# A change to a kernel

A Trainium2 kernel in raw Bass. Each change is traced through the code before it is run; then its result is given, and at the end why.

## The inputs

From the reference program:

~~~python
D_MODEL = 1024
BATCH = 1
SEQ = 512
DEPTH = 4
N_MIXERS = 4
EPS = 1e-6
CONV_WIDTH = 1024
CONV_K = 3
FOX_HEADS = 8
FOX_HEAD_DIM = 128
FOX_WIDTH = FOX_HEADS * FOX_HEAD_DIM
Q_BLOCK = 128
GDN_HEADS = 8
GDN_HEAD_DIM = 128
GDN_WIDTH = GDN_HEADS * GDN_HEAD_DIM
GDN_CONV_K = 4
GDN_CHUNK = 64
SWA_HEADS = 16
SWA_KV_HEADS = 4
SWA_GROUP = SWA_HEADS // SWA_KV_HEADS
SWA_HEAD_DIM = 64
SWA_WIDTH = SWA_HEADS * SWA_HEAD_DIM
SWA_KV_WIDTH = SWA_KV_HEADS * SWA_HEAD_DIM
WINDOW = 128
ROPE_THETA = 10000.0
N_CONV_LAYERS = (DEPTH + 3) // 4
N_FOX_LAYERS = (DEPTH + 2) // 4
N_GDN_LAYERS = (DEPTH + 1) // 4
N_SWA_LAYERS = DEPTH // 4
DEPTH_2 = 2
N_MIXERS_2 = 2
PLE_DIM = 256
D_FF = 4 * D_MODEL
HG_KDIM = 128
HG_HEADS = D_MODEL // HG_KDIM
HG_VDIM = D_MODEL // HG_HEADS
HG_QK = HG_HEADS * HG_KDIM
HG_V = HG_HEADS * HG_VDIM
HG_CHUNK = 64
N_HGRN = (DEPTH_2 + 1) // 2
MLA_HEADS = 16
MLA_Q_RANK = 384
MLA_KV_RANK = 256
MLA_NOPE = 128
MLA_ROPE = 64
MLA_V = 128
ROPE_BASE = 10000.0
def setup_inputs(seed=0):
    out = dict(first_inputs(seed))
    for name, value in second_inputs(seed + 1).items():
        if name != "x":
            out[name + "_2"] = value
    return out
def setup_inputs(seed=0):
    import zlib
    import numpy as np
    out = dict(_drawn_inputs(seed))
    spreads = {}
    factors = {'swa_sinks': 8.0, 'mla_q_norm_2': 5.824}
    for name, (base, spread) in spreads.items():
        noise = np.random.default_rng([zlib.crc32(name.encode()), seed]).standard_normal(out[name].shape)
        drawn = base * np.exp(spread * noise) if base else spread * noise
        out[name] = __import__('jax').numpy.asarray(drawn.astype(out[name].dtype))
    for name, factor in factors.items():
        out[name] = (out[name] * factor).astype(out[name].dtype)
    return out
~~~

## The kernel

This version passes the check below. Parts that the changes do not touch are left out, as marked.

~~~python
import math
from contextlib import ExitStack
import concourse.bass as bass
import numpy as np
from concourse import mybir
F32 = mybir.dt.float32
F32R = mybir.dt.float32r
I32 = mybir.dt.int32
ALU = mybir.AluOpType
ACT = mybir.ActivationFunctionType
AX = mybir.AxisListType
P = 128
S = 512
D = 1024
DT = D // P
EPS = 1e-6
NEG = -1.0e30
SLOTS = 4
AHEAD = SLOTS - 1
CH = 64
NCH = S // CH
H8 = 8
# ... lines 23 to 73 left out
def param_columns():
    at, cols = 0, {}
# ... lines 76 to 90 left out
FIRST_JOB = {}
N_JOBS = 0
for _name, _n in JOBS:
    FIRST_JOB[_name] = N_JOBS
# ... lines 95 to 102 left out
FIRST_SPLIT, _t = {}, 0
for _name, _n in SPLITS:
    FIRST_SPLIT[_name] = _t
# ... lines 106 to 117 left out
XSTEPS = ["load", "conv", "fox", "gdn", "swa", "final", "hg", "mlp0", "ple0", "mla", "mlp1", "ple1"]
X_DONE = {name: (k + 1) * DT for k, name in enumerate(XSTEPS)}
SUMMED = {"conv": "load", "fox": "conv_out", "gdn": "fox_out", "swa": "gdn_out", "hg": "swa_out", "final": "swa_squares",
          "hg_post": "hg_out", "mla_post": "mla_outb"}
SUMMED_BY = {phase: stage for stage, phase in SUMMED.items()}
RAW = {"conv": (4, "norm_w", 0), "fox": (2, "norm_w", DT), "gdn": (2, "norm_w", 2 * DT), "swa": (2, "norm_w", 3 * DT),
# ... lines 124 to 135 left out
        self.eng, self.sem, self.base, self.k = eng, sem, 0, 0
# ... lines 137 to 143 left out
        self.base, self.k, self.per = self.entry + i * per, 0, per
    def leave(self, trips):
        assert self.k == self.per, (self.k, self.per)
        self.base, self.k = self.entry + trips * self.per, 0
def at(buf, i, n=None):
    return buf[:, bass.ds(i, 1), :].rearrange("p a n -> p (a n)")
# ... lines 150 to 166 left out
        def sem(name):
            if name not in sems:
                sems[name] = ctx.enter_context(nc.semaphore(name))
            return sems[name]
        K = Names()
        K.nc, K.sem, K.cols, K.out, K.weights, K.x_t, K.p_t, K.masks = nc, sem, cols, out, weights, x_t, p_t, masks
        K.consts_in, K.params_in, K.positions, K.positions_2, K.sinks_in = consts, params, positions, positions_2, sinks
        K.const, K.const_r = both("const", [P, n_const])
        K.param = sb("param", [P, n_params])
        K.sinks = sb("sink_rows", [P, 16])
        K.hg_cols = sb("hg_columns", [P, 2 * DT])
        K.raw = sb("weights_raw", [P, SLOTS, D])
        K.w_hi = sb("weights_high", [P, SLOTS, D], F32R)
        K.w_lo = sb("weights_low", [P, SLOTS, D], F32R)
        K.X = sb("residual", [P, DT, S])
        K.M = sb("mixed", [P, DT, S])
        K.act_hi = sb("activations_high", [P, 2 * DT, S], F32R)
        K.act_lo = sb("activations_low", [P, 2 * DT, S], F32R)
        K.ident_r = sb("ident_r", [P, P], F32R)
        K.mask_r = sb("mask_r", [P, 2 * P], F32R)
        K.sel_r = sb("select_rows", [P, 2, P], F32R)
        K.sq = sb("squares", [P, 2, S])
        K.rstd, K.rstd_r = both("rstd", [P, S])
        K.root, K.root_r = both("root", [P, S])
        K.y, K.y_r = both("to_split", [P, 2, S])
        K.work = sb("work", [P, WORK])
        K.ps = [ctx.enter_context(nc.psum_tensor(f"bank{k}", [P, S], F32)) for k in range(8)]
        K.job_sems = dict(raw=[sem(f"raw_full{k}") for k in range(SLOTS)], high=sem("weights_high_ready"),
                          low=sem("weights_low_ready"), done=sem("jobs_done"),
                          bank=[sem(f"bank_free{k}") for k in range(SLOTS)])
# ... lines 197 to 199 left out
        K.c = c
        K.col = lambda name, j: K.param[:, cols[name] + j:cols[name] + j + 1]
# ... lines 202 to 260 left out
            e.eng, e.K, e.steps = dve, K, Chain(dve, sem("vector_steps"))
            for k in range(SLOTS):
                dve.sem_inc(K.job_sems["bank"][k], 1)
# ... lines 264 to 266 left out
            dve.wait_ge(sem("x_ready"), X_DONE[stages[-1]])
            dve.sem_inc(sem("finished"), 1)
def weight_high(e, c, i=None):
    js, s, off = e.K.job_sems, c % SLOTS, 0 if i is None else i
    e.eng.wait_ge(js["raw"][s], off * 16 + 16 * (c // SLOTS + 1))
    if c >= SLOTS:
        e.eng.wait_ge(js["done"], off * SLOTS + c - SLOTS + 1)
    e.K.nc.scalar.activation(e.K.w_hi[:, s, :], e.K.raw[:, s, :], ACT.Copy).then_inc(js["high"], 1)
def weight_low(e, c, i=None):
    K, s, off = e.K, c % SLOTS, 0 if i is None else i
# ... lines 277 to 287 left out
def job_wait(e, c, i=None):
    off = 0 if i is None else i
    e.eng.wait_ge(e.K.job_sems["done"], off * SLOTS + c + 1)
def bank_of(e, c):
    return e.K.ps[c % SLOTS]
def release(e, c):
    e.eng.sem_inc(e.K.job_sems["bank"][c % SLOTS], 1)
# ... lines 295 to 303 left out
    K, s = e.K, c % SLOTS
# ... lines 305 to 318 left out
    e.eng.wait_ge(e.K.sem("split_done"), FIRST_SPLIT[stage] + n)
def split_high(e, stage, k, tile, src):
    e.eng.wait_ge(e.K.sem("y_done"), FIRST_SPLIT[stage] + k + 1)
# ... lines 322 to 325 left out
                                ALU.subtract).then_inc(e.K.sem("split_done"), 1)
STAT_BANK = 7
def stat_scalar(e, stage, source, ready):
    K, (n, feats) = e.K, STAT_SIZE[stage]
# ... lines 330 to 339 left out
    K = e.K
# ... lines 341 to 343 left out
    K, (n, _) = e.K, STAT_SIZE[stage]
# ... lines 345 to 360 left out
def inverse_root(e, out, tmp, src, bias=None):
    e.steps.step(e.K.nc.scalar.activation(tmp, src, ACT.Ln, bias=e.K.c("eps") if bias is None else bias))
    e.steps.wait()
    return e.K.nc.scalar.activation(out, tmp, ACT.Exp, scale=-0.5)
def root_scalar(e, stage):
    K, (n, _) = e.K, STAT_SIZE[stage]
# ... lines 367 to 375 left out
def norm_split_vector(e, stage, split, source, weight, col0, n, tile0=0, free_after=None):
    K = e.K
# ... lines 378 to 382 left out
                e.eng.wait_ge(K.sem("split_done"), FIRST_SPLIT[split] + max(k - 1, 0))
            K.nc.vector.scalar_tensor_tensor(K.y[:, k % 2, :], source[:, k, :], K.col(weight, col0 + k), K.rstd[:, :],
                                             ALU.mult, ALU.mult).then_inc(K.sem("y_done"), 1)
        if k:
            split_low(e, split, k - 1, tile0 + k - 1, K.y[:, (k - 1) % 2, :])
def norm_split_parts(e, split, n, tile0=0):
# ... lines 389 to 391 left out
def norm_split_scalar(e, split, n, tile0=0):
# ... lines 393 to 400 left out
    K = e.K
    e.eng.wait_ge(K.sem("split_high_done"), FIRST_SPLIT[stage + "_raw"] + k + 1)
    K.nc.vector.scalar_tensor_tensor(K.act_lo[:, k, :], K.X[:, k, :], raw_col(K, stage, k), K.act_hi[:, k, :].bitcast(F32),
                                     ALU.mult, ALU.subtract).then_inc(K.sem("split_done"), 1)
def raw_opening(e, stage, c, sum_at=1):
    K = e.K
# ... lines 407 to 419 left out
    K, (n, _) = e.K, STAT_SIZE[stage]
# ... lines 421 to 427 left out
def renorm_vector(e, stage, c, fix_at=4):
    K, v, order = e.K, e.K.nc.vector, list(RAW).index(stage)
    jobs, split = RAW[stage][0], stage + "_h"
    stat_vector(e, stage)
    for k in range(DT + 1):
        if k == fix_at:
            for r in range(jobs):
                e.eng.wait_ge(K.sem("opened"), OPENED[stage] + r + 1)
                bank = bank_of(e, c + r)[:, :]
                v.tensor_tensor(bank, bank, K.rstd[:, :], ALU.mult).then_inc(K.job_sems["done"], 1)
        if k < DT:
            if k < EARLY:
                e.eng.wait_ge(K.sem("raw_used"), order * EARLY + k + 1)
            else:
                e.eng.wait_ge(K.sem("opened"), OPENED[stage] + jobs)
            e.eng.wait_ge(K.sem("split_done"), FIRST_SPLIT[split] + max(k - 1, 0))
            v.scalar_tensor_tensor(K.y[:, k % 2, :], K.X[:, k, :], raw_col(K, stage, k), K.rstd[:, :], ALU.mult, ALU.mult) \
                .then_inc(K.sem("y_done"), 1)
        if k:
            split_low(e, split, k - 1, k - 1, K.y[:, (k - 1) % 2, :])
        yield
# ... lines 449 to 453 left out
    e.eng.wait_ge(e.K.sem("x_ready"), X_DONE[XSTEPS[XSTEPS.index(stage) - 1]] - DT + k + 1)
# ... lines 455 to 464 left out
def out_pe(e, phase, split, tiles=B_TILES, skip=0):
    c0 = FIRST_JOB[phase]
# ... lines 467 to 475 left out
        c0 = FIRST_JOB[phase]
        self.e, self.c0, self.split, self.n = e, c0, split, n
# ... lines 478 to 490 left out
def ahead_act(e, phase, done=0):
    c0 = FIRST_JOB[phase]
    if SUMMED_BY.get(phase) in RAW:
# ... lines 494 to 505 left out
    K, n, first = e.K, i * SLOTS + r, FIRST_SQUARE[stage]
# ... lines 507 to 511 left out
        e.eng.wait_ge(K.sem("x_ready"), n + X_DONE[step] - DT + 1)
# ... lines 513 to 516 left out
def add_square(e, stage, i, r):
    K, n, first = e.K, i * SLOTS + r, FIRST_SQUARE[stage]
    e.eng.wait_ge(K.sem("square_ready"), n + first + 1)
    e.eng.wait_ge(K.sem("square_used"), n + first)
    K.nc.vector.tensor_tensor(K.root[:, :], K.root[:, :], K.sq[:, (first + r) % 2, :], ALU.add) \
        .then_inc(K.sem("square_used"), 1)
def out_residual_dve(e, phase):
    K, c0, v, stage = e.K, FIRST_JOB[phase], e.K.nc.vector, SUMMED_BY[phase]
# ... lines 525 to 533 left out
        e.eng.sem_inc(K.sem("x_ready"), 1)
# ... lines 535 to 544 left out
    e.eng.sem_inc(K.sem("y_done"), DT)
def conv_pe(e):
    c0 = FIRST_JOB["conv"]
# ... lines 548 to 559 left out
    K, b, c0 = e.K, conv_buffers(e.K), FIRST_JOB["conv"]
# ... lines 561 to 601 left out
        e.eng.wait_ge(K.sem("y_done"), i + FIRST_SPLIT["conv_y"] + 1)
        K.nc.scalar.activation(at(K.act_hi, i + DT), K.y[:, 0, :], ACT.Copy).then_inc(K.sem("split_high_done"), 1)
    ahead_act(e, "conv_out", 1)
def conv_dve(e):
    K, b, c0, v = e.K, conv_buffers(e.K), FIRST_JOB["conv"], e.K.nc.vector
# ... lines 607 to 621 left out
    e.eng.sem_inc(K.sem("x_ready"), DT)
    e.eng.sem_inc(K.sem("y_done"), DT)
# ... lines 624 to 632 left out
    v.tensor_copy(K.mask_r[:, :], K.M[:, 0, 0:2 * P]).then_inc(K.sem("masks_ready"), 1)
# ... lines 634 to 637 left out
    with e.eng.Fori(0, DT) as i:
        e.steps.enter(i, 6)
        e.steps.wait()
        e.eng.wait_ge(K.sem("split_done"), i + FIRST_SPLIT["conv_y"])
        e.steps.step(v.tensor_copy(b.taps, K.param[:, bass.ds(i * 3 + K.cols["conv_w_conv"], 3)]))
        job_wait(e, c0 + 2, i)
# ... lines 644 to 658 left out
        v.tensor_tensor(K.y[:, 0, :], b.t, b.z, ALU.mult).then_inc(K.sem("y_done"), 1)
        split = FIRST_SPLIT["conv_y"]
        e.eng.wait_ge(K.sem("split_high_done"), i + split + 1)
        v.tensor_tensor(at(K.act_lo, i + DT), K.y[:, 0, :], at(K.act_hi, i + DT).bitcast(F32),
                        ALU.subtract).then_inc(K.sem("split_done"), 1)
        e.steps.leave(DT)
    out_residual_dve(e, "conv_out")
def evacuated(e, c, i=None):
    off = 0 if i is None else i
    e.eng.wait_ge(e.K.job_sems["bank"][c % SLOTS], off + c // SLOTS + 2)
# ... lines 669 to 677 left out
def y_pair_scalar(e, split, i):
    e.eng.wait_ge(e.K.sem("y_done"), i + FIRST_SPLIT[split] + 1)
    e.K.nc.scalar.activation(at(e.K.act_hi, i + DT), e.K.y[:, 0, :], ACT.Copy).then_inc(e.K.sem("split_high_done"), 1)
def y_pair_vector(e, split, i):
    e.eng.wait_ge(e.K.sem("split_high_done"), i + FIRST_SPLIT[split] + 1)
    e.K.nc.vector.tensor_tensor(at(e.K.act_lo, i + DT), e.K.y[:, 0, :], at(e.K.act_hi, i + DT).bitcast(F32),
                                ALU.subtract).then_inc(e.K.sem("split_done"), 1)
def fox_buffers(K):
    b = Names()
    (b.q, b.k, b.v, b.z, b.neg_c, b.x, b.e, b.sel, b.v_tok, b.p, b.pt, b.mx, b.nmax, b.sum, b.rec, b.mask, b.lowest) = carve(
        K, (S,), (S,), (S,), (S,), (S,), (S,), (S,), (P,), (QT, P), (2, S), (QT, S), (QT,), (QT,), (QT,), (QT,), (S,), (1,))
# ... lines 689 to 693 left out
def fox_pe(e):
    K, b, nc, c0 = e.K, fox_buffers(e.K), e.K.nc, FIRST_JOB["fox"]
# ... lines 696 to 701 left out
    def head(i, more):
        fill = all_parts(*[job_parts(e, c0 + 3 + r, i) for r in range(4 if more else 1)])
        if not more:
            fill = all_parts(fill, begun.chunks())
        evacuated(e, c0 + 2, i)
        e.eng.wait_ge(K.sem("fox_t_used"), i * 5 + 1)
        settle(e)
        for t in range(QT):
            ins = nc.tensor.transpose(tb[:, t * P:(t + 1) * P], b.v[:, t * P:(t + 1) * P], K.c("ident"))
        ins.then_inc(K.sem("fox_t_ready"), 1)
        evacuated(e, c0, i)
        evacuated(e, c0 + 1, i)
        e.eng.wait_ge(K.sem("fox_sel"), i + 1)
        def scores(q):
            bank, n = K.ps[4 + q % 2], (q + 1) * P
            e.eng.wait_ge(K.sem("fox_s_used"), i * QT + q + 1)
            settle(e)
            nc.tensor.matmul(bank[:, 0:n], b.q[:, q * P:n], b.k[:, 0:n], start=True, stop=False)
            nc.tensor.matmul(bank[:, 0:n], b.pick, b.rows[:, 0:n], start=False, stop=True) \
                .then_inc(K.sem("fox_s_ready"), 1)
        def transposed(q):
            e.eng.wait_ge(K.sem("fox_p_ready"), i * QT + q + 1)
            e.eng.wait_ge(K.sem("fox_t_used"), i * 5 + q + 2)
            settle(e)
            for t in range(q + 1):
                ins = nc.tensor.transpose(tb[:, t * P:(t + 1) * P], b.p[:, q % 2, t * P:(t + 1) * P], K.c("ident"))
            ins.then_inc(K.sem("fox_t_ready"), 1)
        for step, q, parts in ((scores, 0, 1), (scores, 1, 4), (transposed, 0, 2), (scores, 2, 3), (transposed, 1, 2),
                               (scores, 3, 4), (transposed, 2, 4), (transposed, 3, 2)):
            step(q)
            take(fill, parts)
        e.eng.wait_ge(K.sem("fox_t_used"), i * 5 + 6)
        e.eng.wait_ge(K.sem("fox_o_used"), i + 1)
        settle(e)
        for t in range(QT):
            ins = nc.tensor.matmul(K.ps[OUT_BANK][:, t * P:S], b.v_tok[:, t, :], b.pt[:, t, t * P:S],
                                   start=t == 0, stop=t == QT - 1)
        ins.then_inc(K.sem("fox_o_ready"), 1)
        take(fill, 10)
# ... lines 741 to 745 left out
def fox_act(e):
    K, b, nc, c0, cf = e.K, fox_buffers(e.K), e.K.nc, FIRST_JOB["fox"], FIRST_JOB["fox_f"]
# ... lines 748 to 756 left out
    def head(i, more):
        for r in range(3):
            job_wait(e, c0 + r, i)
            nc.scalar.activation((b.q, b.k, b.v)[r], bank_of(e, c0 + r)[:, :], ACT.Copy,
                                 scale=P ** -0.5 if r == 0 else 1.0).then_inc(K.job_sems["bank"][(c0 + r) % SLOTS], 1)
        weight_high(e, c0 + 3 + AHEAD, i)
        for q in range(QT):
            e.eng.wait_ge(K.sem("fox_nmax"), i * QT + q + 1)
            if q >= 2:
                e.eng.wait_ge(K.sem("fox_t_ready"), i * 5 + q)
            nc.scalar.activation(b.p[:, q % 2, 0:(q + 1) * P], K.ps[4 + q % 2][:, 0:(q + 1) * P], ACT.Exp,
                                 bias=b.nmax[:, q:q + 1], accum_out=b.sum[:, q:q + 1]).then_inc(K.sem("fox_e"), 1)
            if more and q >= 2:
                weight_high(e, c0 + q + 2 + AHEAD, i)
        job_wait(e, c0 + 3, i)
        nc.scalar.activation(b.z, bank_of(e, c0 + 3)[:, :], ACT.Silu).then_inc(K.job_sems["bank"][(c0 + 3) % SLOTS], 1)
        if not more:
            weight_high(e, FIRST_JOB["fox_out"] + AHEAD)
        y_pair_scalar(e, "fox_y", i)
        if more:
            weight_high(e, c0 + 6 + AHEAD, i)
# ... lines 778 to 781 left out
def fox_dve(e):
    K, b, nc, c0, cf, st = e.K, fox_buffers(e.K), e.K.nc, FIRST_JOB["fox"], FIRST_JOB["fox_f"], e.steps
# ... lines 784 to 786 left out
    job_wait(e, cf)
# ... lines 788 to 814 left out
    with e.eng.Fori(0, H8) as i:
# ... lines 816 to 818 left out
        v.tensor_copy(b.v_tok, tb[:, :].rearrange("p (a b) -> p a b", a=QT)).then_inc(K.sem("fox_t_used"), 1)
        def top(q):
# ... lines 821 to 826 left out
            v.tensor_scalar(b.nmax[:, q:q + 1], b.mx[:, q:q + 1], -1.0, None, ALU.mult).then_inc(K.sem("fox_nmax"), 1)
# ... lines 828 to 843 left out
        e.eng.wait_ge(K.sem("split_done"), i + FIRST_SPLIT["fox_y"])
        v.tensor_tensor(K.y[:, 0, :], K.ps[OUT_BANK][:, :], b.z, ALU.mult).then_inc(K.sem("y_done"), 1)
# ... lines 846 to 876 left out
def job_with_waits(e, c, i, tiles, split, skip=0):
    parts = job_parts(e, c, i, tiles)
    for k in range(len(tiles)):
        split_wait(e, split, k + 1 + skip)
        next(parts)
def opening(e, c, split, tiles=A_TILES):
    pair = [job_parts(e, c + r, None, tiles) for r in range(2)]
    for k in range(len(tiles)):
        split_wait(e, split, k + 1)
        for parts in pair:
            next(parts)
def job_parts(e, c, i=None, tiles=A_TILES, signal=None):
    K, s, dst = e.K, c % SLOTS, bank_of(e, c)[:, :]
    job_start(e, c, i, 1)
    for k, t in enumerate(tiles):
# ... lines 892 to 897 left out
        if k == len(tiles) - 1:
            ins.then_inc(K.sem(signal) if signal else K.job_sems["done"], 1)
        yield ins
def take(parts, n):
    for _ in range(n):
        next(parts, None)
# ... lines 904 to 906 left out
GC = 128
NG = S // GC
# ... lines 909 to 923 left out
    b.qd, b.o, b.r, b.gates, b.tmp = (m[:, k * S:(k + 1) * S] for k in range(3, 8))
# ... lines 925 to 937 left out
def gdn_pe(e):
# ... lines 939 to 954 left out
    def norm_sum(part, j, c):
        e.eng.wait_ge(K.sem("gdn_square"), j * 2 + part + 1)
        mm(bank_of(e, c)[:, :], ones, b.t[:, part, :], start=True, stop=True).then_inc(K.sem("gdn_norm_sum"), 1)
# ... lines 958 to 962 left out
    def head(i, more):
# ... lines 964 to 1096 left out
def gdn_act(e):
# ... lines 1098 to 1105 left out
    def fetch(r, i=None):
        j, c = (0, c0 + r) if i is None else (i + 1, c0 + 4 + r)
        job_wait(e, c, i)
        act(b.u[:, r, 3:515], bank_of(e, c)[:, :], ACT.Copy).then_inc(K.sem("gdn_fetched"), 1)
# ... lines 1110 to 1112 left out
    def silu(part, i=None):
        j = 0 if i is None else i + 1
        e.eng.wait_ge(K.sem("gdn_conv"), j * 3 + part + 1)
        act(b.x[:, part, :], b.t[:, part, :], ACT.Silu).then_inc(K.sem("gdn_silu"), 1)
        e.eng.wait_ge(K.sem("gdn_silu"), j * 3 + part + 1)
        act(b.t[:, part, :], b.x[:, part, :], ACT.Square).then_inc(K.sem("gdn_square"), 1)
    def roots(i=None):
        j, c = (0, c0) if i is None else (i + 1, c0 + 4)
        nc.scalar.preload_act_table_set("natural_log_exp_and_others")
        for part in range(2):
            e.eng.wait_ge(K.sem("gdn_norm_sum"), j * 2 + part + 1)
            act(b.t[:, part, :], bank_of(e, c + part)[:, :], ACT.Ln, bias=K.c("eps")) \
                .then_inc(K.job_sems["bank"][(c + part) % SLOTS], 1)
# ... lines 1126 to 1128 left out
    def y_high(i):
        e.eng.wait_ge(K.sem("y_done"), i + FIRST_SPLIT["gdn_y"] + 1)
        act(at(K.act_hi, i + DT), b.o, ACT.Copy).then_inc(K.sem("split_high_done"), 1)
# ... lines 1132 to 1136 left out
    job_wait(e, cb)
# ... lines 1138 to 1146 left out
    act(b.eg[32:40, :], b.eg[32:40, :], ACT.Ln, bias=one[32:40, :]).then_inc(K.sem("gdn_ln"), 1)
# ... lines 1148 to 1152 left out
    act(b.eg[32:40, :], b.bg[32:40, :], ACT.Exp).then_inc(K.sem("gdn_eg"), 1)
# ... lines 1154 to 1161 left out
    def head(i, first, more):
# ... lines 1163 to 1166 left out
        for l in range(1, 6):
            ring.wait(f"w{l}", i)
            ring.read(f"w{l}", act(b.w, by_chunk(ring.bank(f"w{l}")[:, 0:NG * CH]), ACT.Copy))
            if l == 1:
                weight_high(e, c0 + 3 + AHEAD, i)
                job_wait(e, c0 + 3, i)
                act(b.z, bank_of(e, c0 + 3)[:, :], ACT.Copy).then_inc(K.job_sems["bank"][(c0 + 3) % SLOTS], 1)
# ... lines 1174 to 1178 left out
            if l == 3:
                e.eng.wait_ge(K.sem("gdn_conv"), i * 3 + 3)
                act(b.x[:, 2, :], b.t[:, 2, :], ACT.Silu).then_inc(K.sem("gdn_silu"), 1)
# ... lines 1182 to 1192 left out
        act(b.z, b.z, ACT.Silu).then_inc(K.sem("gdn_z"), 1)
# ... lines 1194 to 1199 left out
        if not first:
            e.eng.wait_ge(K.sem("split_done"), i + FIRST_SPLIT["gdn_y"])
        act(b.r, K.ps[7][:, :], ACT.Square, scale=P ** -0.5).then_inc(K.sem("gdn_o_square"), 1)
        act(b.o, K.ps[7][:, :], ACT.Copy, scale=K.col("gdn_norm_w", 0)).then_inc(K.sem("gdn_o_free"), 1)
# ... lines 1204 to 1216 left out
def gdn_pool(e):
    K, b, nc, c0 = e.K, gdn_buffers(e.K), e.K.nc, FIRST_JOB["gdn"]
    tt = nc.gpsimd.tensor_tensor
    def head(i, more):
        for r in range(4 if more else 2):
            weight_low(e, c0 + 3 + AHEAD + r, i)
        if not more:
            return
        e.eng.wait_ge(K.sem("gdn_o_rstd"), i + 1)
        e.eng.wait_ge(K.sem("gdn_o_free"), i + 2)
        tt(b.o, b.o, b.r, ALU.mult).then_inc(K.sem("gdn_scaled"), 1)
        e.eng.wait_ge(K.sem("gdn_z"), i + 1)
        e.eng.wait_ge(K.sem("gdn_scaled"), i + 1)
        tt(b.o, b.o, b.z, ALU.mult).then_inc(K.sem("y_done"), 1)
        e.eng.wait_ge(K.sem("split_high_done"), i + FIRST_SPLIT["gdn_y"] + 1)
        tt(at(K.act_lo, i + DT), b.o, at(K.act_hi, i + DT).bitcast(F32), ALU.subtract).then_inc(K.sem("split_done"), 1)
# ... lines 1233 to 1235 left out
def gdn_dve(e):
# ... lines 1237 to 1239 left out
    gates, tmp, gated = b.gates, b.tmp, slice(32, 40)
# ... lines 1241 to 1248 left out
    renorm = renorm_vector(e, "gdn", cb)
# ... lines 1250 to 1287 left out
    x, eg, g = b.r[gated, :], b.eg[gated, :], gates[gated, :]
    first = convolutions(0, (0, 1))
    job_wait(e, cb)
    step(v.tensor_scalar(x, bank_of(e, cb)[gated, :], K.col("gdn_dt_bias", 0)[gated, :], None, ALU.add))
    take(renorm, 1)
    v.scalar_tensor_tensor(eg, x, -1.0, x, ALU.mult, ALU.min).then_inc(K.sem("gdn_dt"), 1)
# ... lines 1294 to 1305 left out
    v.tensor_copy(b.bg[0:CH, :], gates[0:CH, :]).then_inc(K.sem("gdn_gates"), 1)
# ... lines 1307 to 1310 left out
    v.tensor_copy(b.tok, by_chunk(K.ps[4][:, 0:NG * CH])).then_inc(K.sem("gdn_tok_in"), 1)
# ... lines 1312 to 1328 left out
    def head(i, more):
# ... lines 1330 to 1429 left out
    last, split = H8 - 1, FIRST_SPLIT["gdn_y"] + H8
# ... lines 1431 to 1434 left out
    v.tensor_tensor(b.o, b.o, b.z, ALU.mult).then_inc(K.sem("y_done"), 1)
    e.eng.wait_ge(K.sem("split_high_done"), split)
    v.tensor_tensor(K.act_lo[:, last + DT, :], b.o, K.act_hi[:, last + DT, :].bitcast(F32),
                    ALU.subtract).then_inc(K.sem("split_done"), 1)
# ... lines 1439 to 1466 left out
def fetch_positions(e, source, n_before):
    e.eng.wait_ge(e.K.sem("position_room"), n_before + 1)
    e.eng.dma_start(e.K.root[:, :].bitcast(I32), source.broadcast_to([P, S])).then_inc(e.K.sem("position"), 16)
# ... lines 1470 to 1494 left out
def swa_pe(e):
# ... lines 1496 to 1526 left out
    for t in range(SWA_STEPS):
        p, trip, s = t // 4, t // 2, t % 2
        next_q, z = swa_jobs(t)
        more = next_q is not None
# ... lines 1531 to 1588 left out
def swa_act(e):
# ... lines 1590 to 1593 left out
    def evacuate(c, dst, func=ACT.Copy, scale=1.0):
        job_wait(e, c)
        act(dst, bank_of(e, c)[:, :], func, scale=scale).then_inc(K.job_sems["bank"][c % SLOTS], 1)
# ... lines 1597 to 1602 left out
    for t in range(SWA_STEPS):
# ... lines 1604 to 1609 left out
        for half in range(2):
            ph = (b.p0, b.p1)[half]
            e.eng.wait_ge(K.sem("swa_max"), t * 2 + half + 1)
            for q in range(QT):
                first, j = P if q == 0 else 0, 4 * half + q
                act(ph[:, q, first:256], swa_scores(ring, half, q, use), ACT.Exp, bias=b.nmax[:, j:j + 1],
                    accum_out=b.sum[:, j:j + 1]).then_inc(K.sem("swa_e"), 1)
# ... lines 1617 to 1630 left out
def swa_dve(e):
# ... lines 1632 to 1656 left out
    for t in range(SWA_STEPS):
# ... lines 1658 to 1696 left out
        evacuated(e, z)
        first = t + FIRST_SPLIT["swa_y"]
        e.eng.wait_ge(K.sem("split_done"), first)
        v.tensor_tensor(K.y[:, 0, :], ring.bank(o)[:, :], b.z, ALU.mult).then_inc(K.sem("y_done"), 1)
        e.eng.wait_ge(K.sem("y_done"), first + 1)
        e.eng.sem_inc(ring.free[ring.find(o)[1]], 1)
        y_pair_vector(e, "swa_y", t)
# ... lines 1704 to 1710 stand in the diff
    K = e.K
    K.nc.tensor.matmul(K.ps[FINAL_BANK][:, :], K.c("ones")[:, 0:P], hg_final(K).sum, start=True, stop=True) \
        .then_inc(K.sem("sum_ready"), 1)
def final_act(e):
# ... lines 1715 to 1733 stand in the diff
            m = at(K.M, i * SLOTS + r)
            src = bank_of(e, c0 + r)[:, :]
            ins = K.nc.vector.tensor_tensor(m, src, m, ALU.add) if add else K.nc.vector.tensor_copy(m, src)
            ins.then_inc(count, 1)
            e.eng.wait_ge(count, i * SLOTS + r + base + 1)
            release(e, c0 + r)
            if phase in SUMMED_BY:
                add_square(e, SUMMED_BY[phase], i, r)
def post_pe(e, step):
    stat_tensor(e, step + "_post")
def post_act(e, step):
    K = e.K
    stat_scalar(e, step + "_post", K.M, lambda k: e.eng.wait_ge(K.sem("m_ready"), M_DONE[step] - DT + k + 1))
def post_dve(e, step, weight, col0, split=None):
    K, v = e.K, e.K.nc.vector
    stat_vector(e, step + "_post")
    for k in range(DT + 1):
        if k < DT:
            e.steps.step(v.scalar_tensor_tensor(K.M[:, k, :], K.M[:, k, :], K.col(weight, col0 + k), K.rstd[:, :],
                                                ALU.mult, ALU.mult))
        if k:
            e.eng.wait_ge(e.steps.sem, e.steps.base + e.steps.k - (1 if k < DT else 0))
            v.tensor_tensor(K.X[:, k - 1, :], K.X[:, k - 1, :], K.M[:, k - 1, :], ALU.add).then_inc(K.sem("x_ready"), 1)
        if split and k > 1:
            split_low(e, split, k - 2, k - 2, K.X[:, k - 2, :])
    if split:
        split_low(e, split, DT - 1, DT - 1, K.X[:, DT - 1, :])
    e.eng.wait_ge(K.sem("x_ready"), X_DONE[step])
HG_USES = ["vt", "at0", "at1", "ke0", "ke1", "ks0", "ks1", "o_norm"]
# ... lines 1763 to 1771 stand in the diff
def hg_half(a, half):
    return a.rearrange("p (n h j) -> p n h j", h=2, j=CH)[:, :, half, :]
def hg_pe(e):
    K, b, nc, c0, mm = e.K, hg_buffers(e.K), e.K.nc, FIRST_JOB["hg"], e.K.nc.tensor.matmul
    ring = Ring(e, "hg_aux", (4, 5, 6), HG_USES)
    ident = K.c("ident")
    raw_opening(e, "hg", c0)
    final_pe(e)
    opening(e, c0 + 2, "hg_h")
    e.eng.wait_ge(K.sem("hg_begin"), 1)
    for r in range(4, 6):
        job(e, c0 + r)
    def head(i, jobs):
        fill = all_parts(*[job_parts(e, c0 + 6 + r, i) for r in range(jobs)])
        take(fill, 4)
        evacuated(e, c0 + 3, i)
# ... lines 1788 to 1792 left out
        e.eng.wait_ge(K.sem("hg_decayed"), i * 2 + 2)
# ... lines 1794 to 1820 left out
        for d in range(2):
# ... lines 1822 to 1825 left out
            for n in HG_ORDER[d][0:3]:
                ins = mm(block(ring.bank(f"ks{d}"), n), ke[:, n, :], b.v_tok[:, n, :], start=True, stop=True)
# ... lines 1828 to 1833 left out
        for n in range(NG):
            dst = block(O, n)
            mm(dst, b.v_tok[:, n, :], b.attn[:, n, :], start=True, stop=False)
            if n > 0:
                ins = mm(dst, b.st0[:, n, :], block(b.fd[:, 0, :], n), start=False, stop=n == NG - 1)
            if n < NG - 1:
                ins = mm(dst, b.st1[:, n, :], block(b.fd[:, 1, :], n), start=False, stop=True)
        ins.then_inc(K.sem("hg_o"), 1)
        take(fill, 3)
        e.eng.wait_ge(K.sem("hg_o_square"), i + 1)
        ring.claim("o_norm", i)
        ring.written(mm(ring.bank("o_norm")[:, :], K.c("ones")[:, 0:P], b.r, start=True, stop=True))
# ... lines 1846 to 1854 stand in the diff
def hg_act(e):
    K, b, nc, c0, act, st = e.K, hg_buffers(e.K), e.K.nc, FIRST_JOB["hg"], e.K.nc.scalar.activation, e.steps
    ring = Ring(e, "hg_aux", (4, 5, 6), HG_USES)
    weight_high(e, c0 + AHEAD)
    root_scalar(e, "hg")
    e.eng.wait_ge(K.sem("hg_lb_in"), 1)
# ... lines 1861 to 1868 stand in the diff
            e.eng.wait_ge(K.sem("hg_k_end"), i * 2 + 2)
        for d in range(2):
            job_wait(e, c + d, i)
            act(b.f[:, d, :], bank_of(e, c + d)[:, :], ACT.Sigmoid).then_inc(K.job_sems["bank"][(c + d) % SLOTS], 1)
    def logs(i=None):
        j = 0 if i is None else i + 1
        nc.scalar.preload_act_table_set("natural_log_exp_and_others")
        if i is not None:
            e.eng.wait_ge(K.sem("hg_decayed"), i * 2 + 2)
        for d in range(2):
            e.eng.wait_ge(K.sem("hg_f"), j * 2 + d + 1)
            act(b.eg[:, d, :], b.f[:, d, :], ACT.Ln).then_inc(K.sem("hg_log"), 1)
    def decays(i=None):
        j = 0 if i is None else i + 1
        for d in range(2):
            e.eng.wait_ge(K.sem("hg_cum"), j * 2 + d + 1)
            act(b.ki[:, d, :], b.g[:, d, :], ACT.Exp, scale=-1.0).then_inc(K.sem("hg_exp"), 1)
            act(b.eg[:, d, :], b.g[:, d, :], ACT.Exp).then_inc(K.sem("hg_exp"), 1)
# ... lines 1887 to 1891 left out
    def evacuate(r, dst, scale, i=None):
        c = c0 + r if i is None else c0 + 4 + r
        job_wait(e, c, i)
        act(dst, bank_of(e, c)[:, :], ACT.Copy, scale=scale).then_inc(K.job_sems["bank"][c % SLOTS], 1)
    def head(i, more, jobs):
        if more:
# ... lines 1898 to 1903 stand in the diff
        if more:
            decays(i)
# ... lines 1906 to 1911 stand in the diff
            weight_high(e, c0 + 8 + AHEAD, i)
        ring.wait("o_norm", i)
        ring.read("o_norm", act(b.r, ring.bank("o_norm")[:, :], ACT.Ln, bias=K.c("eps")))
        ring.wait_read("o_norm", i)
        act(b.r, b.r, ACT.Exp, scale=-0.5).then_inc(K.sem("hg_o_rstd"), 1)
        if more:
# ... lines 1918 to 1929 stand in the diff
    to_ends()
    evacuate(3, b.v, 1.0)
    weight_high(e, c0 + 4 + AHEAD)
    weight_high(e, c0 + 5 + AHEAD)
    with e.eng.Fori(0, H8 - 1) as i:
# ... lines 1935 to 1947 stand in the diff
def hg_dve(e):
    K, b, nc, c0, st, v = e.K, hg_buffers(e.K), e.K.nc, FIRST_JOB["hg"], e.steps, e.K.nc.vector
    ring = Ring(e, "hg_aux", (4, 5, 6), HG_USES)
    def step(ins):
        st.step(ins)
        st.wait()
    rows = K.param[:, K.cols["hg_lb_logits_2"]:K.cols["hg_lb_logits_2"] + 3 * DT].rearrange("p (a t) -> p a t", a=3)
# ... lines 1955 to 1961 stand in the diff
    step(v.reciprocal(b.t8, b.t8))
# ... lines 1963 to 1970 stand in the diff
        step(v.tensor_copy(b.hp[:, 1:2], b.one_lb[:, bass.ds(j, 1)]))
        for d in range(2):
            f = b.f[:, d, :]
            evacuated(e, c + d, i)
            step(v.tensor_scalar(f, f, b.hp[:, 1:2], b.hp[:, 0:1], ALU.mult, ALU.add))
            e.eng.sem_inc(K.sem("hg_f"), 1)
    def sums(i=None):
        j = 0 if i is None else i + 1
        for d in range(2):
            e.eng.wait_ge(K.sem("hg_log"), j * 2 + d + 1)
            g, lg = b.g[:, d, :], b.eg[:, d, :]
# ... lines 1982 to 1985 left out
    def decays(i=None):
# ... lines 1987 to 1991 left out
        for d in range(2):
            g, eg = b.g[:, d, :], b.eg[:, d, :]
            e.eng.wait_ge(K.sem("hg_exp"), j * 4 + 2 * d + 2)
            step(v.tensor_tensor(by_chunk(g), b.gl[:, d, :].unsqueeze(2).broadcast_to([P, NCH, CH]), by_chunk(g), ALU.subtract))
            e.eng.sem_inc(K.sem("hg_to_end"), 1)
            st.step(v.tensor_tensor(b.ki[:, d, :], b.ki[:, d, :], b.k[:, d, :], ALU.mult))
            step(v.tensor_copy(b.end[:, d, :].unsqueeze(2), by_chunk(eg)[:, :, end_at[d]:end_at[d] + 1]))
            pairs = b.end[:, d, :].rearrange("p (n h) -> p n h", h=2)
            st.step(v.tensor_tensor(b.end2[:, d, :].unsqueeze(2), pairs[:, :, 0:1], pairs[:, :, 1:2], ALU.mult))
# ... lines 2001 to 2004 left out
        evacuated(e, c0 + 2 if i is None else c0 + 6, i)
        if i is not None:
            e.eng.wait_ge(K.sem("hg_o"), i + 1)
        for d in range(2):
            step(v.tensor_tensor(b.fd[:, d, :], b.q, b.eg[:, d, :], ALU.mult))
            e.eng.sem_inc(K.sem("hg_decayed"), 1)
    def head(i, more):
        if more:
# ... lines 2013 to 2018 stand in the diff
            st.step(v.tensor_tensor(hg_half(a, half), hg_half(a, half), other, ALU.mult))
        for d in range(2):
            scale(b.k[:, d, :], d, d)
        st.wait()
        e.eng.sem_inc(K.sem("hg_k_scaled"), 1)
        for d in range(2):
            scale(b.fd[:, d, :], d, 1 - d)
        ring.read("at0", v.tensor_tensor(b.attn, by_block(ring.bank("at0")[:, :]),
                                         K.c("upto").unsqueeze(1).broadcast_to([P, NG, GC]), ALU.mult))
        ring.read("at1", v.tensor_tensor(b.back, by_chunk(ring.bank("at1")[:, 0:NG * CH]),
                                         K.c("from").unsqueeze(1).broadcast_to([P, NG, CH]), ALU.mult))
        ring.wait_read("at0", i)
        ring.wait_read("at1", i)
        for rows in HALVES:
# ... lines 2033 to 2038 stand in the diff
            for k in range(3):
                n, nxt = order[k], order[k + 1]
                src = block(ring.bank(f"ks{d}"), n)
                if k == 0:
                    ins = v.tensor_copy(S_[:, nxt, :], src)
                else:
                    ins = v.scalar_tensor_tensor(S_[:, nxt, :], S_[:, n, :], b.end2[:, d, n:n + 1], src, ALU.mult, ALU.add)
                step(ins)
            e.eng.sem_inc(ring.free[ring.find(f"ks{d}")[1]], 1)
        e.eng.sem_inc(K.sem("hg_states"), 1)
        if more:
            decays(i)
        st.step(v.tensor_copy(b.hp[:, 2:3], K.param[:, bass.ds(i + K.cols["hg_o_norm_2"], 1)]))
        st.wait()
# ... lines 2053 to 2074 stand in the diff
TRIP = DT // SLOTS
def mlp_pe(e, name):
    c0 = FIRST_JOB[name]
    prenorm_pe(e, name, c0)
    def second(q):
        with e.eng.Fori(0, TRIP) as i:
# ... lines 2081 to 2088 left out
    with e.eng.Fori(0, 3) as n:
        with e.eng.Fori(0, TRIP) as i:
# ... lines 2091 to 2096 left out
def mlp_act(e, name):
    K, relu, c0 = e.K, mlp_buffers(e.K), FIRST_JOB[name]
    prenorm_act(e, name)
    with e.eng.Fori(0, 4) as q:
        with e.eng.Fori(0, TRIP) as i:
            for r in range(SLOTS):
                trip, n = q * 2 * TRIP + i, i * SLOTS + r
                weight_high(e, c0 + r + AHEAD, trip)
                job_wait(e, c0 + r, trip)
                e.eng.wait_ge(K.sem("y_done"), q * DT + n + FIRST_SPLIT[name + "_y"])
                K.nc.scalar.activation(relu, bank_of(e, c0 + r)[:, :], ACT.Relu).then_inc(K.sem("relu_done"), 1)
                e.eng.wait_ge(K.sem("y_done"), q * DT + n + FIRST_SPLIT[name + "_y"] + 1)
                K.nc.scalar.activation(at(K.act_hi, n + DT), K.y[:, 0, :], ACT.Copy).then_inc(K.sem("split_high_done"), 1)
# ... lines 2110 to 2113 left out
def mlp_dve(e, name, layer):
# ... lines 2115 to 2120 left out
    with e.eng.Fori(0, 4) as q:
        with e.eng.Fori(0, TRIP) as i:
            for r in range(SLOTS):
# ... lines 2124 to 2126 left out
                e.eng.wait_ge(K.sem("split_done"), first)
                v.scalar_tensor_tensor(K.y[:, 0, :], bank_of(e, c0 + r)[:, :], 0.0, relu, ALU.max, ALU.mult) \
                    .then_inc(K.sem("y_done"), 1)
                e.eng.wait_ge(K.sem("y_done"), first + 1)
                release(e, c0 + r)
                e.eng.wait_ge(K.sem("split_high_done"), first + 1)
                v.tensor_tensor(at(K.act_lo, n + DT), K.y[:, 0, :], at(K.act_hi, n + DT).bitcast(F32),
                                ALU.subtract).then_inc(K.sem("split_done"), 1)
        with e.eng.Fori(0, TRIP) as i:
            for r in range(SLOTS):
# ... lines 2137 to 2140 left out
                job_wait(e, c0 + DT + r, trip)
                m = at(K.M, n)
                v.tensor_tensor(m, bank_of(e, c0 + r)[:, :], m, ALU.add).then_inc(K.sem("m_ready"), 1)
# ... lines 2144 to 2149 left out
def ple_pe(e, name):
# ... lines 2151 to 2157 left out
    for k in range(2):
# ... lines 2159 to 2163 left out
        e.eng.sem_inc(e.K.job_sems["done"], 1)
    ring.wait_read("e3", NTH_PLE[name] * 2 + 1)
    post_pe(e, name)
def ple_act(e, name, layer):
# ... lines 2168 to 2170 left out
    for k in range(DT):
        x_wait(e, name, k)
        act(K.act_hi[:, k, :], K.X[:, k, :], ACT.Copy).then_inc(K.sem("split_high_done"), 1)
# ... lines 2174 to 2177 left out
    with e.eng.Fori(0, TRIP) as i:
        for r in range(SLOTS):
            weight_high(e, c0 + r + AHEAD, i)
            job_wait(e, c0 + r, i)
            act(at(K.M, i * SLOTS + r), bank_of(e, c0 + r)[:, :], ACT.Sigmoid).then_inc(K.job_sems["bank"][(c0 + r) % SLOTS], 1)
# ... lines 2183 to 2185 left out
def ple_dve(e, name, layer):
# ... lines 2187 to 2190 left out
    e.eng.sem_inc(K.sem("y_done"), DT + 2)
# ... lines 2192 to 2194 left out
    for n in range(DT):
        use = PLE_USES[n % 4]
        if n % 4 == 0:
            job_wait(e, proj + n // 4)
# ... lines 2199 to 2201 left out
        v.tensor_tensor(K.M[:, n, :], ring.bank(use)[:, :], K.M[:, n, :], ALU.mult).then_inc(K.sem("m_ready"), 1)
# ... lines 2203 to 2212 left out
def mla_buffers(K):
    b = Names()
    (qr, v_tok0, v_tok1, p, pt0, pt1) = carve(K, (DT, S), (QT, P), (QT, P), (2, S), (QT, S), (QT, S))
    mx, sums, rec = K.sinks[:, 0:4], K.sinks[:, 4:8], K.sinks[:, 8:12]
# ... lines 2217 to 2231 left out
def mla_pe(e):
# ... lines 2233 to 2247 left out
    for k in range(4):
# ... lines 2249 to 2254 left out
        e.eng.sem_inc(K.job_sems["done"], 1)
# ... lines 2256 to 2272 left out
def mla_pair_pe(e, b, ring, ident, trip, c, i, s):
# ... lines 2274 to 2279 left out
    e.eng.sem_inc(K.job_sems["done"], 1)
# ... lines 2281 to 2284 left out
    product(e, c + 1, bank_of(e, c + 1)[:, :], [11, 12], 4).then_inc(K.job_sems["done"], 1)
# ... lines 2286 to 2323 left out
def mla_act(e):
# ... lines 2325 to 2330 left out
    for r in range(6):
        weight_high(e, c0 + r + AHEAD)
        job_wait(e, c0 + r)
        bank = K.job_sems["bank"][(c0 + r) % SLOTS]
        act(K.M[:, r, :] if r < 5 else b.k_raw, bank_of(e, c0 + r)[:, :], ACT.Copy).then_inc(bank, 1)
# ... lines 2336 to 2341 left out
    for k in range(4):
        weight_high(e, c0 + k + AHEAD)
        job_wait(e, c0 + k)
        act(mla_turned(b, 2 * k), bank_of(e, c0 + k)[:, :], ACT.Copy, scale=scale).then_inc(K.job_sems["bank"][(c0 + k) % SLOTS], 1)
# ... lines 2346 to 2349 left out
    for part, out in ((0, "mla_outa"), (1, "mla_outb")):
        c0 = FIRST_JOB[("mla_a", "mla_b")[part]]
        with e.eng.Fori(0, 2) as i:
            for s in range(2):
                trip, c, per = i + 2 * part, c0 + 2 * s, len(mla_uses())
                weight_high(e, c + AHEAD, i)
                job_wait(e, c, i)
                act(b.qn_hi[:, 0, :], bank_of(e, c)[:, :], ACT.Copy, scale=scale).then_inc(K.sem("mla_high"), 1)
# ... lines 2358 to 2370 left out
                job_wait(e, c + 1, i)
                act(b.v[:, 0, :], bank_of(e, c + 1)[:, :], ACT.Copy).then_inc(K.job_sems["bank"][(c + 1) % SLOTS], 1)
# ... lines 2373 to 2392 left out
def mla_dve(e):
# ... lines 2394 to 2429 left out
    e.eng.sem_inc(K.sem("y_done"), 2 * DT)
    for part, out in ((0, "mla_outa"), (1, "mla_outb")):
        c0 = FIRST_JOB[("mla_a", "mla_b")[part]]
        with e.eng.Fori(0, 2) as i:
            st.enter(i, 2 * MLA_STEPS)
            for s in range(2):
# ... lines 2436 to 2438 left out
                v.scalar_tensor_tensor(b.qn_lo[:, 0, :], bank_of(e, c)[:, :], scale, b.qn_hi[:, 0, :].bitcast(F32),
                                       ALU.mult, ALU.subtract).then_inc(K.job_sems["bank"][c % SLOTS], 1)
# ... lines 2441 to 2449 left out
                for what in MLA_VECTOR_ORDER:
# ... lines 2451 to 2459 left out
                    elif what[0] == "s":
                        mx = b.stat(b.mx, h, q)
                        ring.wait(use, trip)
                        v.tensor_reduce(mx, ring.bank(use)[:, :], AX.X, ALU.max, negate=True).then_inc(K.sem(f"mla_max{h}"), 1)
# ... lines 2464 to 2468 left out
                    else:
                        t = i * 4 + 2 * s + h
                        ring.wait(use, trip)
                        e.eng.wait_ge(K.sem("split_high_done"), t + part * DT + FIRST_SPLIT["mla_y"] + 1)
                        v.tensor_tensor(at(K.act_lo, t), ring.bank(use)[:, :], at(K.act_hi, t).bitcast(F32),
                                        ALU.subtract).then_inc(K.sem("split_done"), 1)
                        e.eng.wait_ge(K.sem("split_done"), t + part * DT + FIRST_SPLIT["mla_y"] + 1)
# ... lines 2476 to 2506 left out
def weight_jobs(w):
# ... lines 2508 to 2528 left out
    hg = w["hg_w_in_2"][0]
# ... lines 2530 to 2598 left out
~~~

## The check

Each version is built for the chip and then run in the instruction-level simulator with its race detector on. The run must end, and the outputs must be finite and agree with the reference within bounds. A version can fail by a data race, a semaphore race, a deadlock, NaN or inf, wrong values, a read of memory that it has not written, or a refusal by the build. The simulator fills memory that was never written with NaN and refuses most reads of bytes that still belong to an earlier tile.

## Change 1, to the kernel above

~~~diff
--- before.py
+++ after.py
@@ -1704,7 +1704,7 @@
     out_residual_dve(e, "swa_out")
 def hg_final(K):
     b = Names()
-    b.sum, b.tmp, b.rstd = K.M[:, 7, :], K.M[:, 6, :], K.M[:, 5, :]
+    b.sum, b.tmp, b.rstd = K.M[:, 7, :], K.M[:, 6, :], hg_buffers(K).r1
     return b
 FINAL_BANK = 6
 def final_pe(e):
@@ -1715,19 +1715,27 @@
     K, b = e.K, hg_final(e.K)
     e.eng.wait_ge(K.sem("sum_ready"), list(SUMMED).index("final") + 1)
     inverse_root(e, b.rstd, b.tmp, K.ps[FINAL_BANK][:, :]).then_inc(K.sem("rstd_ready"), 1)
-def final_dve(e):
+def final_dve(e, k):
     K = e.K
     stat_vector(e, "final")
-    for k in range(DT):
-        K.nc.vector.scalar_tensor_tensor(K.X[:, k, :], K.X[:, k, :], K.col("final_norm_w", k), hg_final(K).rstd,
-                                         ALU.mult, ALU.mult).then_inc(K.sem("x_ready"), 1)
-    e.eng.wait_ge(K.sem("x_ready"), X_DONE["final"])
+    K.nc.vector.scalar_tensor_tensor(K.X[:, k, :], K.X[:, k, :], K.col("final_norm_w", k), hg_final(K).rstd,
+                                     ALU.mult, ALU.mult).then_inc(K.sem("x_ready"), 1)
 def out_m_dve(e, phase, step, add=False, before_end=DT):
     K, c0 = e.K, FIRST_JOB[phase]
     count, base = K.sem("m_ready"), M_DONE[step] - before_end
     if phase in SUMMED_BY:
         e.steps.step(K.nc.vector.memset(K.root[:, :], 0.0))
         e.steps.wait()
+    if phase == "hg_out":
+        for n in range(DT):
+            job_wait(e, c0 + n)
+            K.nc.vector.tensor_copy(K.M[:, n, :], bank_of(e, c0 + n)[:, :]).then_inc(count, 1)
+            e.eng.wait_ge(count, base + n + 1)
+            release(e, c0 + n)
+            final_dve(e, n)
+            add_square(e, SUMMED_BY[phase], 0, n)
+        e.eng.wait_ge(K.sem("x_ready"), X_DONE["final"])
+        return
     with e.eng.Fori(0, DT // SLOTS) as i:
         for r in range(SLOTS):
             job_wait(e, c0 + r, i)
@@ -1763,9 +1771,9 @@
 HG_ORDER = [list(range(NG)), list(range(NG))[::-1]]
 def hg_buffers(K):
     b = Names()
-    (b.f, b.fd, b.g, b.k, b.eg, b.v_tok, b.ke0, b.ke1, b.st0, b.st1, b.attn, b.back, b.r, b.gl, b.end, b.end2, b.hp, b.mx, b.lb,
+    (b.f, b.fd, b.g, b.k, b.eg, b.v_tok, b.ke0, b.ke1, b.st0, b.st1, b.attn, b.back, b.r, b.r1, b.gl, b.end, b.end2, b.hp, b.mx, b.lb,
      b.one_lb, b.e3, b.t8) = carve(
-        K, (2, S), (2, S), (2, S), (2, S), (2, S), (NG, P), (NG, P), (NG, P), (NG, P), (NG, P), (NG, GC), (NG, CH), (S,),
+        K, (2, S), (2, S), (2, S), (2, S), (2, S), (NG, P), (NG, P), (NG, P), (NG, P), (NG, P), (NG, GC), (NG, CH), (S,), (S,),
         (2, NCH), (2, NCH), (2, NG), (4,), (DT,), (DT,), (DT,), (3, DT), (DT,))
     b.q, b.v, b.ki = K.root[:, :], K.rstd[:, :], K.sq
     return b
@@ -1846,9 +1854,9 @@
         take(fill, 32)
     with e.eng.Fori(0, H8 - 1) as i:
         head(i, 4)
-    head(H8 - 1, 2)
+    head(H8 - 1, 4)
     c0 = FIRST_JOB["hg_gate"]
-    for r in range(4, DT):
+    for r in range(6, DT):
         job(e, c0 + r)
     out_pe(e, "hg_out", "hg_y")
     post_pe(e, "hg")
@@ -1861,8 +1869,6 @@
     act(b.e3, b.e3, ACT.Exp).then_inc(K.sem("hg_lb_e"), 1)
     h = norm_split_parts(e, "hg_h", DT)
     take(h, 6)
-    final_act(e)
-    take(h, DT)
     def gates(i=None):
         c = c0 if i is None else c0 + 4
         if i is not None:
@@ -1898,6 +1904,13 @@
             gates(i)
             weight_high(e, c0 + 6 + AHEAD, i)
             logs(i)
+        else:
+            e.eng.wait_ge(K.sem("hg_decayed"), 2 * H8)
+            gate_silu(0)
+            y_pair_scalar(e, "hg_y", 0)
+            weight_high(e, c0 + 6 + AHEAD, i)
+            gate_silu(1)
+            weight_high(e, c0 + 7 + AHEAD, i)
         for d in range(2):
             ring.wait(f"ke{d}", i)
             ring.read(f"ke{d}", act((b.ke0, b.ke1)[d], by_block(ring.bank(f"ke{d}")[:, :]), ACT.Copy))
@@ -1906,6 +1919,9 @@
             evacuate(2, b.q, P ** -0.5, i)
             weight_high(e, c0 + 7 + AHEAD, i)
             to_ends(i)
+        else:
+            y_pair_scalar(e, "hg_y", 1)
+            nc.scalar.preload_act_table_set("natural_log_exp_and_others")
         e.eng.wait_ge(K.sem("hg_o"), i + 1)
         act(b.r, K.ps[7][:, :], ACT.Square, scale=P ** -0.5).then_inc(K.sem("hg_o_square"), 1)
         if more:
@@ -1918,12 +1934,19 @@
             evacuate(3, b.v, 1.0, i)
             weight_high(e, c0 + 9 + AHEAD, i)
         else:
-            weight_high(e, c0 + 6 + AHEAD, i)
-            weight_high(e, c0 + 7 + AHEAD, i)
+            weight_high(e, c0 + 8 + AHEAD, i)
+            weight_high(e, c0 + 9 + AHEAD, i)
+    def gate_silu(t):
+        c, split = FIRST_JOB["hg_gate"] + t, FIRST_SPLIT["hg_y"]
+        job_wait(e, c)
+        e.eng.wait_ge(K.sem("y_done"), t + split)
+        act(b.q, bank_of(e, c)[:, :], ACT.Silu).then_inc(K.job_sems["bank"][c % SLOTS], 1)
     gates()
+    take(h, DT)
     weight_high(e, c0 + 1 + AHEAD)
     weight_high(e, c0 + 2 + AHEAD)
     logs()
+    final_act(e)
     decays()
     evacuate(2, b.q, P ** -0.5)
     weight_high(e, c0 + 3 + AHEAD)
@@ -1935,13 +1958,10 @@
         head(i, True, 4)
     head(H8 - 1, False, 2)
     c0 = FIRST_JOB["hg_gate"]
-    split = FIRST_SPLIT["hg_y"]
-    for t in range(DT):
-        if t >= 4:
+    for t in range(2, DT):
+        if t >= 6:
             weight_high(e, c0 + t + AHEAD)
-        job_wait(e, c0 + t)
-        e.eng.wait_ge(K.sem("y_done"), t + split)
-        act(b.q, bank_of(e, c0 + t)[:, :], ACT.Silu).then_inc(K.job_sems["bank"][(c0 + t) % SLOTS], 1)
+        gate_silu(t)
         y_pair_scalar(e, "hg_y", t)
     ahead_act(e, "hg_out")
     post_act(e, "hg")
@@ -1955,7 +1975,8 @@
     step(v.tensor_tensor(b.mx, rows[:, 0, :], rows[:, 1, :], ALU.max))
     step(v.tensor_tensor(b.mx, b.mx, rows[:, 2, :], ALU.max))
     v.tensor_tensor(b.e3, rows, b.mx.unsqueeze(1).broadcast_to([P, 3, DT]), ALU.subtract).then_inc(K.sem("hg_lb_in"), 1)
-    take(renorm_vector(e, "hg", c0), 2 * DT)
+    renorm = renorm_vector(e, "hg", c0)
+    take(renorm, 7)
     e.eng.wait_ge(K.sem("hg_lb_e"), 1)
     step(v.tensor_tensor(b.t8, b.e3[:, 0, :], b.e3[:, 1, :], ALU.add))
     step(v.tensor_tensor(b.t8, b.t8, b.e3[:, 2, :], ALU.add))
@@ -1963,8 +1984,12 @@
     step(v.tensor_tensor(b.lb, b.e3[:, 0, :], b.t8, ALU.mult))
     step(v.tensor_scalar(b.one_lb, b.lb, -1.0, 1.0, ALU.mult, ALU.add))
     ring.begin()
-    e.eng.sem_inc(K.sem("hg_begin"), 1)
     end_at = (CH - 1, 0)
+    def gated(t):
+        evacuated(e, FIRST_JOB["hg_gate"] + t)
+        e.eng.wait_ge(K.sem("split_done"), t + FIRST_SPLIT["hg_y"])
+        v.tensor_tensor(K.y[:, 0, :], K.M[:, t, :], b.q, ALU.mult).then_inc(K.sem("y_done"), 1)
+        y_pair_vector(e, "hg_y", t)
     def gates(i=None):
         j, c = (0, c0) if i is None else (i + 1, c0 + 4)
         st.step(v.tensor_copy(b.hp[:, 0:1], b.lb[:, bass.ds(j, 1)]))
@@ -2013,6 +2038,8 @@
             gates(i)
         ring.wait("vt", i)
         ring.read("vt", v.tensor_copy(b.v_tok, by_block(ring.bank("vt")[:, :])))
+        if not more:
+            gated(0)
         ring.wait("at1", i)
         def scale(a, d, half):
             other = b.end[:, d, :].rearrange("p (n h) -> p n h", h=2)[:, :, 1 - half:2 - half].broadcast_to([P, NG, CH])
@@ -2033,6 +2060,8 @@
             st.step(v.tensor_tensor(b.attn[rows, :, rows], b.attn[rows, :, rows], b.back[rows, :, :], ALU.add))
         if more:
             sums(i)
+        else:
+            gated(1)
         for d in range(2):
             order, S_ = HG_ORDER[d], (b.st0, b.st1)[d]
             ring.wait(f"ks{d}", i)
@@ -2053,22 +2082,17 @@
         e.eng.wait_ge(K.sem("hg_o_rstd"), i + 1)
         step(v.scalar_tensor_tensor(at(K.M, i), K.ps[7][:, :], b.hp[:, 2:3], b.r, ALU.mult, ALU.mult))
     gates()
+    take(renorm, DT)
+    e.eng.sem_inc(K.sem("hg_begin"), 1)
     sums()
     decays()
-    final_dve(e)
     with e.eng.Fori(0, H8 - 1) as i:
         st.enter(i, HG_STEPS)
         head(i, True)
         st.leave(H8 - 1)
     head(H8 - 1, False)
-    c0 = FIRST_JOB["hg_gate"]
-    with e.eng.Fori(0, DT // SLOTS) as i:
-        for r in range(SLOTS):
-            t = i * SLOTS + r
-            evacuated(e, c0 + r, i)
-            e.eng.wait_ge(K.sem("split_done"), t + FIRST_SPLIT["hg_y"])
-            v.tensor_tensor(K.y[:, 0, :], at(K.M, t), b.q, ALU.mult).then_inc(K.sem("y_done"), 1)
-            y_pair_vector(e, "hg_y", t)
+    for t in range(2, DT):
+        gated(t)
     out_m_dve(e, "hg_out", "hg")
     post_dve(e, "hg", "post_mix_norm_2", 0)
 HG_STEPS = 36
~~~

### Trace

1. Hunks in order.
 - `hg_final`: `b.rstd` moves from `K.M[:, 5, :]` to a new work buffer `r1`.
 - `final_dve(e, k)` does one tile per call. `out_m_dve` gets an unrolled path for "hg_out" that interleaves copy, release, final scaling and square sum.
 - `hg_buffers`: `r1`, shape (S,), between `r` and `gl`.
 - `hg_pe`: the last head takes 4 fill jobs, and the trailing loop starts at 6.
 - `hg_act`: `final_act` goes after `logs()`, `take(h, DT)` goes after `gates()`, and gates 0 and 1 run in the last head through `gate_silu`.
 - `hg_dve`: renorm is split 7 + rest, `hg_begin` comes later, and `gated(0)`, `gated(1)` run in the last head.

2. Space. `hg_buffers` totals 5·1024 + 5·512 + 512 + 256 + 512 + 512 + 100 = 9572 words. `mla_buffers` carves 4096 + 512 + 512 + 1024 + 2048 + 2048 = 10240 words from the same helper. The new sum is smaller by 668 words. The name and the shape are inserted at the same position, so unpacking agrees.

3. Who writes `r1` before `final_dve` reads it? `inverse_root(e, b.rstd, b.tmp, ...)` writes it and increments `rstd_ready`; `final_dve` calls `stat_vector(e, "final")` first. No other name covers those bytes, so all heads leave them alone. The body of `stat_vector` is left out; it now runs eight times for "final". "final" is in `SUMMED`, whose sum is accumulated elsewhere, and a repeated wait on a count already reached is harmless. No printed line shows an increment in it.

4. `final_act` later: are `M[:, 6, :]`, `M[:, 7, :]` and bank 6 still intact? The PE reads M7 in `final_pe`, before the heads. The Vector engine writes M6 in head 6, long after it has waited on `hg_exp` from `decays()`, which the Scalar engine issues after `final_act`. The Trainium skill calls the Scalar queue strict FIFO, and the Exp reading `tmp` precedes those instructions. Bank 6 is also in the ring (4, 5, 6). Its first ring claim follows `evacuated(e, c0 + 3, i)`, which needs `evacuate(3, b.v, 1.0)`, still issued after `final_act`. Ordered.

5. Opening order, possible cycle. The Scalar engine takes 6 splits, then `gates()` waits on jobs c0 and c0+1. Those `done` increments come from renorm at k = 4. The Vector engine takes k = 0..6: its last `split_low` is tile 5, whose high part is the sixth split. It then runs `gates()`, whose `evacuated` needs the two Sigmoids. Those need nothing from tiles 6 and 7. Next, `take(h, DT)` meets `take(renorm, DT)`, giving tiles 6 and 7.
 PE `opening` then gets all 8 splits, and `hg_begin` follows on the Vector queue without needing PE jobs c0+2 onward. No cycle.

6. `b.v` is `K.rstd`, and renorm at k = 7 still reads `K.rstd`. `evacuate(3, b.v)` overwrites it only after `take(h, DT)`, whose eighth split waits for the last `y_done`. Closed by that wait. Likewise the first write to `b.f` waits for the finished opening jobs.

7. Job numbers. The opening does c0..c0+5, and seven heads add 28, reaching c0+33, which is gate 1 (32 jobs belong to hg). The last head with 4 adds c0+34..37, gates 2 to 5; `range(6, DT)` continues at gate 6. Weights: head 6 ends at `c0 + 9 + AHEAD` plus 24 = c0+36; head 7 gives c0+37, 38, 39, 40; then t = 6 and 7 give gate 9 and 10, that is c0+41 and 42. No gap and no repeat.

8. Banks in the last head. Gate 4 reuses gate 0's bank and gate 5 reuses gate 1's; `gate_silu(0)` and `gate_silu(1)` release them early on the Scalar queue. Gates 2 and 3 reuse the banks of q and v of head 7, evacuated in trip 6 (q at `evacuate(2, ..., i)`, v at `evacuate(3, ..., i)`).

9. `gate_silu(0)` writes `b.q`, which is `K.root`. The readers of the old q are `decays` on the Vector engine. `hg_decayed` reaches 2 at the start plus 2 in each of seven trips = 16, and the added wait is `2 * H8` = 16. `gate_silu(1)` waits `y_done` at split + 1, so the product of tile 0 has already read `b.q`. Closed.

10. Cycle between `gated` and the head? Scalar: silu 0, then `y_pair_scalar(0)` needs `gated(0)`, which comes after `vt` on the Vector queue. `vt` needs PE and `evacuated(c0 + 3, 7)`, met in trip 6. `gated(0)` then needs only that high part. `gated(1)` follows the reads of at0 and at1; `y_pair_scalar(1)` follows the ke reads, and ke needs vt and at0 freed, both earlier. No cycle here.

11. A tighter wait: `weight_high(e, c0 + 7 + AHEAD, i)` is for c0+38 and needs `done` to include c0+34, the first fill job of this same head. It now precedes the ke reads on the Scalar queue; in earlier trips it came after them. If the PE stopped for ke before taking that job's parts, this would hang. The PE takes 4 parts at once, and further takes lie in 1788 to 1820, left out. The job is the first of four with about 8 parts each (`take(fill, 32)`). The printed lines show no cycle, yet this is the least secured place.

12. `M` and y buffers: `gated(0)` reads M0, stored in head 0 and waited through `step`. `K.y[:, 0, :]` is rewritten only after `split_done` reaches t + split. Destinations `act_hi[DT + t]` are apart from hg_h's tiles 0 to 7, which the fill jobs still read.

13. `out_m_dve`: n = 0..7 with `add_square(e, ..., 0, n)` gives the count n + first and the buffer (first + n) % 2, as two trips of four did, because SLOTS is even. Releases come after `m_ready` has counted the copy. X is scaled here; its earlier readers, renorm among them, are finished. `x_ready` is waited to `X_DONE["final"]` before `post_dve` adds into X. The memset of `K.root` follows `gated(7)`, whose split was waited for.

14. Activation sets: Silu in the last head is followed by an explicit preload of the log and exp set before the Ln on `o_norm`, and `final_act` runs after the preload in `logs()`. `HG_STEPS` counts are untouched, because `gated` adds no chain step.

15. Weighing: buffers, counts and banks agree. The riskiest new access is the early write of `K.root` by `gate_silu(0)`, closed by `e.eng.wait_ge(K.sem("hg_decayed"), 2 * H8)`. A hang through step 11 remains possible but is not shown. The forecast is a pass.

Verdict before the run: it passes the check (chance of passing: 74 in 100).

### Result

The version passed the check. It also gave the right result on a Trainium2 chip.

## Why change 1 passed

A near version failed with a data race:

~~~text
RaceCondition: Single-core race (core 0)
WRITE(root) without proper synchronization with prior op READ(root) which is DVE instruction #1642, but this WRITE is only synchronized with DVE instructions through #1635.
Prior Instruction I-13769 : DVE TensorTensor out=[dt.float32@work_set+1536:[[10240, 128], [1, 512]]] in=[dt.float32@root_set:[[512, 128], [1, 512]], dt.float32@work_set+4608:[[10240, 128], [1, 512]]] op=AluOpType.mult  update:S[vector_steps]++1
Current Instruction I-1477 : ACT Activation wait:S[y_done]>=112 out=[dt.float32@root_set:[[512, 128], [1, 512]]] in=[dt.float32@bank2_set:[[512, 128], [1, 512]], 0, 1, 0] func=ActivationFunctionType.Silu  update:S[bank_free2]++1
~~~

From that version to this one:

~~~diff
--- before.py
+++ after.py
@@ -1906,4 +1906,5 @@
             logs(i)
         else:
+            e.eng.wait_ge(K.sem("hg_decayed"), 2 * H8)
             gate_silu(0)
             y_pair_scalar(e, "hg_y", 0)
~~~

The place most likely to break was `gate_silu(0)` in the last head. `act(b.q, bank_of(e, c)[:, :], ACT.Silu)` writes `b.q`, which is `K.root`, while the Vector engine may still be reading the head's query there in `decays`: `v.tensor_tensor(b.fd[:, d, :], b.q, b.eg[:, d, :], ALU.mult)`.

The added line keeps it right: `e.eng.wait_ge(K.sem("hg_decayed"), 2 * H8)`. The opening `decays()` gives 2 increments and seven trips give 14, so 16 = 2 * H8 is met only after both multiplies of the last head's query have finished.

The near version lacks only that line. Its message names the pair. The prior read is the multiply into `work_set+1536`, which is `b.fd[:, 1, :]`, with `work_set+4608`, which is `b.eg[:, 1, :]`. The write is the Silu from `bank2` waiting `y_done>=112`.

That wait counts earlier products, and `job_wait` shows only that the gate matmul is done. The Scalar engine was ordered through #1635 against a read at #1642. That point is likely the `hg_to_end` increment, which `decays` makes before those multiplies.

The rule comes from the code and the message: a cross-engine overwrite needs a wait that is met only after the reader has finished; here that is the reader's own count.

The trace in hindsight. The forecast was right. Step 9 decided it: it named the old readers of `b.q`, recounted 2 + 14 = 16 and closed on the line that the near version lacks. 

The pass settles step 11's open doubt: `weight_high(e, c0 + 7 + AHEAD, i)` for c0+38 does not hang in this version.

Step 3 rested on the left-out body of `stat_vector`, step 4 partly on ring claims in left-out lines, step 5 on the unprinted parts of `norm_split_parts`, and step 11 on unprinted takes.

To carry over. When work is pulled forward into a loop's last pass and writes a reused buffer, list the other engine's last readers of that buffer and check that a wait counts their completion; here a wait on an earlier product or on the source job does not.
